# A change to a kernel

A Trainium2 kernel in Tile. Each change is traced through the code before it is run; then its result is given, and at the end why.

## The inputs

From the reference program:

~~~python
D_MODEL = 2048
BATCH = 1
SEQ = 256
DEPTH = 1
GLA_HEADS = 4
GLA_KEY_DIM = D_MODEL // 2
GLA_VAL_DIM = D_MODEL
GLA_HEAD_K = GLA_KEY_DIM // GLA_HEADS
GLA_HEAD_V = GLA_VAL_DIM // GLA_HEADS
GK_RANK = 16
GATE_LOGIT_NORMALIZER = 16.0
GLA_CHUNK = 64
DIFF_HEAD_DIM = 64
DIFF_HEADS = D_MODEL // (2 * DIFF_HEAD_DIM)
DIFF_QK_DIM = DIFF_HEADS * 2 * DIFF_HEAD_DIM
DIFF_VAL_DIM = DIFF_HEADS * 2 * DIFF_HEAD_DIM
Q_BLOCK = 128
SPLIT_SIZES = (
    GLA_KEY_DIM,
    GLA_KEY_DIM,
    GLA_VAL_DIM,
    GLA_VAL_DIM,
    GK_RANK,
    DIFF_QK_DIM,
    DIFF_QK_DIM,
    DIFF_VAL_DIM,
    DIFF_VAL_DIM,
    D_MODEL,
    D_MODEL,
)
N_IN = 4 * GLA_KEY_DIM // 2 + 2 * GLA_VAL_DIM + GK_RANK + 2 * DIFF_QK_DIM + 2 * DIFF_VAL_DIM + 2 * D_MODEL
EPS = 1e-6
kernel_name = "gla_diffattn_gated_hybrid"
_drawn_inputs = setup_inputs
def setup_inputs(seed: int = 0) -> dict:
    key = jax.random.key(seed)
    ks = jax.random.split(key, 13)
    f32 = jnp.float32
    x = jax.random.normal(ks[0], (BATCH, SEQ, D_MODEL), f32)
    pre_norm_g = 1.0 + 0.02 * jax.random.normal(ks[1], (DEPTH, D_MODEL), f32)
    post_norm_g = 1.0 + 0.02 * jax.random.normal(ks[2], (DEPTH, D_MODEL), f32)
    w_in = jax.random.normal(ks[3], (DEPTH, D_MODEL, N_IN), f32) * D_MODEL ** -0.5
    gla_gk_w2 = jax.random.normal(ks[4], (DEPTH, GK_RANK, GLA_KEY_DIM), f32) * GK_RANK ** -0.5
    gla_gk_b = 0.1 * jax.random.normal(ks[5], (DEPTH, GLA_KEY_DIM), f32)
    gla_norm_g = 1.0 + 0.02 * jax.random.normal(ks[6], (DEPTH, GLA_HEAD_V), f32)
    diff_lambda = 0.1 * jax.random.normal(ks[7], (DEPTH, 4, DIFF_HEAD_DIM), f32)
    diff_norm_g = 1.0 + 0.02 * jax.random.normal(ks[8], (DEPTH, 2 * DIFF_HEAD_DIM), f32)
    w_branch_a = jax.random.normal(ks[9], (DEPTH, GLA_VAL_DIM, D_MODEL), f32) * GLA_VAL_DIM ** -0.5
    w_branch_b = jax.random.normal(ks[10], (DEPTH, DIFF_VAL_DIM, D_MODEL), f32) * DIFF_VAL_DIM ** -0.5
    w_out = jax.random.normal(ks[11], (DEPTH, D_MODEL, D_MODEL), f32) * D_MODEL ** -0.5
    return {"x": x, "pre_norm_g": pre_norm_g, "post_norm_g": post_norm_g, "w_in": w_in,
            "gla_gk_w2": gla_gk_w2, "gla_gk_b": gla_gk_b, "gla_norm_g": gla_norm_g,
            "diff_lambda": diff_lambda, "diff_norm_g": diff_norm_g,
            "w_branch_a": w_branch_a, "w_branch_b": w_branch_b, "w_out": w_out}
def setup_inputs(seed=0):
    import zlib
    import numpy as np
    out = dict(_drawn_inputs(seed))
    spreads = {}
    factors = {}
    for name, (base, spread) in spreads.items():
        noise = np.random.default_rng([zlib.crc32(name.encode()), seed]).standard_normal(out[name].shape)
        drawn = base * np.exp(spread * noise) if base else spread * noise
        out[name] = __import__('jax').numpy.asarray(drawn.astype(out[name].dtype))
    for name, factor in factors.items():
        out[name] = (out[name] * factor).astype(out[name].dtype)
    return out
~~~

## The kernel

This version passes the check below. Parts that the changes do not touch are left out, as marked.

~~~python
from contextlib import ExitStack
import concourse.bass as bass
from concourse import mybir
from concourse._compat import with_exitstack
F32 = mybir.dt.float32
F32R = mybir.dt.float32r
BF16 = mybir.dt.bfloat16
U8 = mybir.dt.uint8
AF = mybir.ActivationFunctionType
ALU = mybir.AluOpType
AX = mybir.AxisListType
P = 128
D = 2048
S = 256
KT = D // P
EPS = 1e-6
LAM_INIT = 0.2
LEVELS = (1, 2, 4, 8, 16, 32, 64)
VG = (416, 416, 416, 416, 400)
RANK = 16
AHEAD = 3
PHASE_AHEAD = 4
LANES = 3
X_LOADS = {0: (2, 2), 1: (4, 4), 2: (8, 4), 3: (12, 4)}
ROWS = {"two": 2, "tok": 4, "chan": KT}
WARM = 10
PRODUCTS = (1, 3, 2, 5, 6, 7, 4)
SETS = 10
MERGE = (0, 1, 6, 7)
GLA_GATES = (8, 9)
LEAD = 11
LINKS = {(3, 1): ("a", 0), (2, 0): ("a", 1), (7, 1): ("b", 0), (4, 0): ("b", 1)}
RAWS_AT = ((4, 1, 0), (2, 0, 1), (5, 1, 0))
PAIRS = [(g, pair) for g in range(4) for pair in range(2)]
EARLY = 3
PARTNERED = ((2, 1), (5, 1), (6, 0), (6, 1), (7, 0), (7, 1))
MORE_PARTNERS = ((0, 1, 0), (0, 1, 1), (0, 3, 1), (0, 5, 0))
SPILL_AT = (3, 0, 0)
PACE = {"linear": 1.5, "pairs": 1.75}
BIG = 18
MORE = 16
BRIDGE = 512
PUT_OFF = 6
LATE = (1, 5, 3, 6, 2, 7, 4)
LATE_COLS = ((0, 512), (1536, 1024))
LATE_ORDER = ".....p.p..pp.p.pp.p.p.pp.p.pp" ".pp.pp.p.pp.p.p.pp.p.pp"
BRANCH_COLS = (512, 0)
BRANCH_ORDER = ".p.p.p.p.pp.pp.pp.p.p.p..p"
HALF_SETS = ("ys0", "os0", "os1")
PARTS = ((0, 768, 0), (1024, 1664, 1), (1664, 2048, 0), (768, 1024, 1))
ENDS = ((0, 256, 0), (256, 768, 0), (1536, 2048, 0), (768, 1024, 0))
TURNED = (1024, 1536)
def chunk_plan():
    plan = [("v0", "two", "w_in", [(6144, RANK), (2048, 2 * VG[0] - RANK)])]
    at = 2 * VG[0] - RANK
    for g, n in enumerate(VG[2:]):
        plan.append((f"v{g + 2}", "tok", "w_in", [(2048 + at, n)]))
        at += n
    for hf in range(2):
        for name, base in (("k", 1024), ("q", 0)):
            for c in range(4):
                plan.append((f"{name}{hf}{c}", "chan", "w_in", [(base + 512 * hf + P * c, P)]))
    o = 6144 + RANK
    for s in range(2):
        plan.append((f"set{s}", "set", "w_in", [(o + 10240 + 1024 * s, 1024)]))
    for s in range(2, 6):
        plan.append((f"set{s}", "set", "w_in", [(o + base + 512 * (s - 2), 512) for base in (4096, 6144)]))
    for s in range(2):
        plan.append((f"set{s + 6}", "set", "w_in", [(o + 8192 + 1024 * s, 1024)]))
    for i, s in enumerate(GLA_GATES):
        plan.append((f"set{s}", "set", "w_in", [(4096 + 1024 * i, 1024)]))
    for g in range(4):
        for c in range(4):
            for n, name in enumerate(("dq", "dk")):
                plan.append((f"{name}{g}{c}", "chan", "w_in", [(o + 2048 * n + 512 * g + P * c, P)]))
        for br in range(2):
# ... lines 77 to 83 left out
def tiles_of(n, kind):
    if kind == "set":
        return [(8 * i + 4 * t, 4, 512 * j, 512) for i in range(2) for j in range(2) for t in range(2)]
    if kind == "half":
        return [(4 * i, 4, 512 * j, 512) for i in range(2) for j in range(2)]
    if kind == "late":
        return [(r, 4, 0, n) for r in (8, 12)]
    return [(r, ROWS[kind], 0, n) for r in range(0, KT, ROWS[kind])]
def phase_steps():
    keys = ["v4"] + [f"{name}{hf}{c}" for hf in range(2) for name in ("k", "q") for c in range(4)]
    keys += [f"{name}{g}{c}" for g, pair in PAIRS[:EARLY] for name in ("dq", "dk") for c in (2 * pair, 2 * pair + 1)]
    other = [(key, r, h) for key in keys for r in range(4 if key == "v4" else 1) for h in range(2)]
    slots = [(s, prod, t) for s in range(SETS) for prod in PRODUCTS for t in range(2)]
    mixed = []
    for slot in slots:
        mixed += [("set", *slot, h) for h in range(2)]
        s, prod, t = slot
        for _ in range(((prod, t) in PARTNERED) + (slot in MORE_PARTNERS)):
            mixed.append(other.pop(0))
    return mixed + other
def half_set_steps(name):
    steps = []
    for prod in LATE:
        r = {1: 0, 2: 2}.get(prod)
        steps += [("part", name, prod, h) if r is None else (name, r, h) for h in range(2)]
    return steps
def branch_steps():
    plain = [("y03", r, h) for r in (2, 3) for h in range(2)]
    plain += [(f"y1{g}", r, h) for g in range(2) for r in range(2) for h in range(2)]
    parts = half_set_steps("ys0")
    return [(plain, parts)[n == "p"].pop(0) for n in BRANCH_ORDER]
def late_steps():
    plain = [(f"y1{g}", r, h) for g in (2, 3) for r in range(4) for h in range(2)]
    plain += [(f"o{g}", r, h) for r in range(2) for g in range(2) for h in range(2)]
    parts = half_set_steps("os0") + half_set_steps("os1")
    return [(plain, parts)[n == "p"].pop(0) for n in LATE_ORDER]
@with_exitstack
def hybrid_kernel(ctx: ExitStack, tc, xt, xn, preg, postg, w, w2, gkb, glag, lamv, diffg, ident_d, causal_d, lmask_d, out):
    nc = tc.nc
    pe, act, dve, pool, sp = nc.tensor, nc.scalar, nc.vector, nc.gpsimd, nc.sync
    const = ctx.enter_context(tc.tile_pool(name="const", bufs=1))
    wpool = ctx.enter_context(tc.tile_pool(name="wpool", bufs=3))
    big = ctx.enter_context(tc.tile_pool(name="big", bufs=BIG))
    dram = ctx.enter_context(tc.tile_pool(name="dram", bufs=1, space=bass.MemoryType.DRAM))
    psum = ctx.enter_context(tc.tile_pool(name="psum", bufs=4, space=bass.MemoryType.PSUM))
    joint = ExitStack()
    blocks = joint.enter_context(tc.tile_pool(name="blocks", bufs=2))
    pools = [joint.enter_context(tc.tile_pool(name="first", bufs=2))]
    count = [0]
    def u(shape, name, dtype=F32):
        count[0] += 1
        return big.tile(shape, dtype, tag="u", name=f"{name}_{count[0]}")
    def u2(shape, name, dtype=F32):
        count[0] += 1
        return pools[1].tile(shape, dtype, tag="u2", name=f"{name}_{count[0]}")
    def sm(shape, name, dtype=F32, bufs=2):
        count[0] += 1
        return pools[0].tile(shape, dtype, tag=name, name=f"{name}_{count[0]}", bufs=bufs)
    def t2(shape, name):
        count[0] += 1
        return pools[0].tile(shape, F32, tag="t2", name=f"{name}_{count[0]}", bufs=4 if len(pools) == 1 else 12)
    def spill(t, name):
        count[0] += 1
        d = dram.tile(list(t.shape), t.dtype, name=f"{name}_{count[0]}")
        tc.keep_in_program_order(pool.dma_start(d, t))
        return d
    def fetch(d, name, make, queue=pool):
        t = make(list(d.shape), name, d.dtype)
        tc.keep_in_program_order(queue.dma_start(t, d))
        return t
    def ps(tag):
        count[0] += 1
        return psum.tile([P, 512], F32, tag=tag, name=f"{tag}_{count[0]}")
    def f32(ap):
        return ap.bitcast(F32)
    at = {}
    off = 0
    for key, kind, _, cols in chunk_plan():
        at[key] = []
        for _, rows, _, n in tiles_of(sum(c for _, c in cols), kind):
            at[key].append((off, rows * n))
            off += P * rows * n
    def halves_of(*keys):
        return [(key, r, h) for key in keys for r in range(len(at[key])) for h in range(2)]
    def heads_order(pairs):
        return halves_of(*(f"{name}{g}{c}" for g, pair in pairs for name in ("dq", "dk") for c in (2 * pair, 2 * pair + 1)))
    seq = halves_of("v0", "v2", "v3") + phase_steps()
    seq += heads_order(PAIRS[EARLY:]) + halves_of(*(f"y0{g}" for g in range(4)))[:-4]
    seq += branch_steps() + late_steps() + halves_of("o2", "o3")
# ... lines 173 to 176 left out
    def weights(key, r):
        a, size = at[key][r]
        return w[a : a + P * size].rearrange("(p n) -> p n", p=P), size
    def block(s, i, t):
        return weights(f"set{s}", 2 * i + t)[0]
    def link(s, name, t):
        count[0] += 1
        c = blocks.tile([P, 2048], F32, tag="chain", name=f"{name}_{count[0]}", bufs=6)
        i = (pool if s else sp).dma_start(c, block(s, {"a": 0, "b": 3}[name], t))
        if s:
            tc.keep_in_program_order(i)
        chain[s, name, t] = c
# ... lines 189 to 207 left out
        def accumulate(name, i):
            tc.keep_in_program_order(pool.dma_start(chain[s, name, i][:, c], block(s, 1, i)[:, c], accum_op=ALU.add))
# ... lines 210 to 220 left out
    def part_link(s, name, make=u2):
        first, second = {"b": (3, None), "f": (3, 1), "e": (1, 0)}[name]
        for h in range(2):
            c = slice(1024 * h, 1024 * h + 1024)
            t = chain[s, name, h] = make([P, 1024], f"part_{name}")
            tc.keep_in_program_order(sp.dma_start(t, weights(s, first)[0][:, c]))
            if second is not None:
                tc.keep_in_program_order(pool.dma_start(t, weights(s, second)[0][:, c], accum_op=ALU.add))
# ... lines 229 to 239 left out
    def part_follow(e):
        if e[0] == "part" and e[2] == 5:
            s, h, other = e[1], e[3], chain[e[1], "b", e[3]]
        elif e[0] in HALF_SETS and e[1] == 2:
            s, h = e[0], e[2]
            other = raws[e[0], 2][:, 1024 * h : 1024 * h + 1024]
        else:
            return
        t = chain[s, "e", h]
        dve.tensor_tensor(out=t, in0=t, in1=other, op=ALU.add)
    def load(j):
# ... lines 251 to 254 left out
        if key == "v3" and r == 0:
            for i in range(2):
                link(0, "a", i)
        count[0] += 1
        alive[0] += 1
        raw = raws[key, r] = wpool.tile([P, 2048], F32, tag="raw", name=f"raw_{count[0]}")
# ... lines 261 to 267 left out
    def emit_plain(j, key, r, h):
        n = at[key][r][1] // 2
        if key == "v0":
            if j:
                prep_x(j)
            if 6 <= j < 14:
                square_x(j - 6)
        alive[0] -= h
        return raws[key, r][:, n * h : n * h + n]
    loaded = [0]
    joint_loads = [False]
    joined_stage = [0]
    alive = [0]
    def load_next(done):
        j = max(loaded[0], done)
        while j < len(seq) and not (len(seq[j]) == 3 and seq[j][2] == 0):
            j += 1
        if j < len(seq) and alive[0] < 3:
            load(j)
            loaded[0] = j + 1
    def emit_half():
        j = emitted[0]
        emitted[0] += 1
        e = seq[j]
        while loaded[0] < min(j + 2, len(seq)):
            if len(seq[loaded[0]]) == 3 and seq[loaded[0]][2] == 0:
                load(loaded[0])
            loaded[0] += 1
        joined = e[0] == "set"
        for link_ in part_links.get(e, ()):
            part_link(*link_)
        if e[0] == "part":
            r = chain[e[1], {3: "b", 7: "f"}.get(e[2], "e"), e[3]]
        else:
            r = emit_set(*e[1:]) if joined else emit_plain(j, *e)
        n = r.shape[1]
        if e[0] in ("o2", "o3") and j + 1 < len(seq):
            make = u if e == ("o3", 1, 0) else u2
            hi_t, lo_t = make([P, 1024], "keep", F32R), make([P, 1024], "keep", F32R)
        elif joined_stage[0] and (j - joined_stage[0]) % 4 == 3:
            hi_t, lo_t = u([P, 1024], "hi", F32R), u([P, 1024], "lo", F32R)
        else:
            hi_t = wpool.tile([P, 1024], F32R, tag="hi", name=f"hi_{j}")
            lo_t = wpool.tile([P, 1024], F32R, tag="lo", name=f"lo_{j}")
        fine = 2 if j < 2 else 1
        cuts = [(n * i // fine, n * (i + 1) // fine) for i in range(fine)]
        if j == 0:
            prep_x(0)
            a, b = cuts[0]
            tc.keep_in_program_order(dve.tensor_copy(hi_t[:, a:b], r[:, a:b]))
            a, b = cuts[1]
            tc.keep_in_program_order(act.activation(hi_t[:, a:b], r[:, a:b], AF.Copy))
        for a, b in cuts:
            if j:
                act.activation(hi_t[:, a:b], r[:, a:b], AF.Copy)
            dve.tensor_tensor(out=lo_t[:, a:b], in0=r[:, a:b], in1=f32(hi_t[:, a:b]), op=ALU.subtract)
        if joined:
            follow_set(*e[1:])
        part_follow(e)
        ready[j] = (e, hi_t, lo_t)
    used = [0]
    def take(key):
        j = used[0]
        used[0] += 1
        while emitted[0] < min(j + 1 + (PHASE_AHEAD if joined_stage[0] else AHEAD), len(seq)):
            emit_half()
        e, hi, lo = ready.pop(j)
        assert key in (e, e[0]), (e, key)
        return hi, lo
    xs = [u([P, 2, 2, S], "xs", F32R) for _ in range(8)]
    preg_s = const.tile([P, KT], F32, name="preg_s")
    xraw = [u([P, 4, S], "xraw") for _ in range(4)]
    def load_x(kt, n, queue=sp):
        tc.keep_in_program_order(queue.dma_start(xraw[kt // 4][:, kt % 4 : kt % 4 + n, :], xt[:, kt : kt + n, :]))
    tc.keep_in_program_order(act.dma_start(preg_s, preg))
    load_x(0, 2)
    act.preload_act_table_set("natural_log_exp_and_others")
    def x_ops(kt):
        return xs[kt // 2][:, kt % 2, 0, :], xs[kt // 2][:, kt % 2, 1, :]
    def prep_x(kt):
        i, j = kt // 4, kt % 4
        src = xraw[i][:, j, :]
        g = preg_s[:, kt : kt + 1]
        hi, lo = x_ops(kt)
        for i in (
            act.activation(hi, src, AF.Copy, scale=g),
            dve.scalar_tensor_tensor(out=lo, in0=src, scalar=g, in1=f32(hi), op0=ALU.mult, op1=ALU.subtract),
        ):
            if kt < 2:
                tc.keep_in_program_order(i)
    ssum = t2([P, 512], "ssum")
    def square_x(i):
        src = xraw[i // 2][:, 2 * (i % 2) : 2 * (i % 2) + 2, :].rearrange("p a t -> p (a t)")
        t = t2([P, 512], "xsq") if i else ssum
        tc.keep_in_program_order(act.activation(t, src, AF.Square))
        if i:
            dve.tensor_tensor(out=ssum, in0=ssum, in1=t, op=ALU.add)
    ident = const.tile([P, P], F32, name="ident")
    causal = const.tile([P, 3, P], F32, name="causal")
    lmask = const.tile([P, len(LEVELS) + 2, S], U8, name="lmask")
    gkb_s = const.tile([P, 8], F32, name="gkb_s")
    glag_s = const.tile([P, 4], F32, name="glag_s")
    diffg_s = const.tile([P, 1], F32, name="diffg_s")
    lam_s = sm([P, 4, 64], "lam_s", bufs=1)
    w2_tile = [blocks.tile([P, 8, P], F32, tag="s2h", name="w2_raw", bufs=1).rearrange("p a t -> p (a t)")]
# ... lines 373 to 388 left out
    ones = const.tile([P, P], F32, name="ones")
# ... lines 390 to 393 left out
    for _ in range(WARM):
        pe.matmul(warm[:, :BRIDGE], ones_b[:, :P], ones_b, start=True, stop=True)
    rstd = const.tile([P, 2], F32, name="rstd")
    half_rstd = const.tile([P, 2], F32, name="half_rstd")
    minus_half = const.tile([P, 2], F32, name="minus_half")
    minus_rstd = const.tile([P, 2], F32, name="minus_rstd")
    const.tile([P, 22], F32, name="margin")
    rstd_bc = const.tile([P, S], F32, name="rstd_bc")
    neg_lam = const.tile([P, 1], F32, name="neg_lam")
    neg_scale = const.tile([P, 2, 2], F32, name="neg_scale")
    score_scale = const.tile([P, 2], F32, name="score_scale")
    gla_eps = const.tile([P, 2], F32, name="gla_eps")
    neg_diffg = const.tile([P, 1], F32, name="neg_diffg")
    neg_half = const.tile([P, 8], F32, name="neg_half")
    pool.memset(neg_half, -0.5)
    def rsqrt(dst, src):
        pool.tensor_tensor(out=dst, in0=src, in1=neg_half[:, : src.free_size()], op=ALU.pow)
# ... lines 411 to 426 left out
    def norm_row():
        bank = ps("bg")
        for b in range(2):
            diag = sm([P, P], "diag")
            dve.tensor_scalar(out=diag, in0=ident, scalar1=rstd[:, b : b + 1], scalar2=None, op0=ALU.mult)
            pe.matmul(bank[:, P * b : P * b + P], ones, diag, start=True, stop=True)
        dve.tensor_copy(rstd_bc, bank[:, :S])
    def lam():
        late = tc.keep_in_program_order
        prod = sm([P, 2, 64], "lamp", bufs=1)
        for i in range(2):
            late(dve.tensor_tensor(out=prod[:, i, :], in0=lam_s[:, 2 * i, :], in1=lam_s[:, 2 * i + 1, :], op=ALU.mult))
        dots = sm([P, 2], "lamd", bufs=1)
        dve.tensor_reduce(out=dots, in_=prod, op=ALU.add, axis=AX.X)
        late(act.activation(dots, dots, AF.Exp))
        dve.tensor_scalar(out=neg_lam, in0=dots[:, 1:2], scalar1=dots[:, 0:1], scalar2=-LAM_INIT, op0=ALU.subtract, op1=ALU.add)
        dve.tensor_scalar(out=diffg_s, in0=diffg_s, scalar1=1.0 - LAM_INIT, scalar2=None, op0=ALU.mult)
        dve.tensor_scalar(out=neg_diffg, in0=diffg_s, scalar1=-1.0, scalar2=None, op0=ALU.mult)
    def x_pair(kt):
        return xs[kt // 2][:, kt % 2].rearrange("p i t -> p (i t)")
    tasks = []
    ts, heads = {}, {}
    DONE = object()
    done = set()
    latest = [None]
    eager = set()
    def advance(some):
        with tc.issue_after(latest[0]):
            for task in some:
                r = next(task, DONE)
                (eager.add if r == "go" else eager.discard)(task)
                if r is DONE:
                    tasks.remove(task)
    def pump(n=1):
        advance(tasks[:n])
    def pump_eager():
        advance([task for task in tasks[:2] if task in eager])
    beat = [0.0]
    def tick(part):
        if pinned[0] or not ts:
            return
        beat[0] += part
        pace = PACE["pairs" if "out" in done else "linear"]
        if beat[0] > pace - 0.01:
            beat[0] -= pace
            pump(LANES)
    def product(out, pairs, first, last, **kw):
        for n, (lhs, rhs) in enumerate(pairs):
            i = pe.matmul(out, lhs, rhs, start=first and n == 0, stop=last and n == len(pairs) - 1, **kw)
        return i.ins
# ... lines 477 to 496 left out
    def mm(*args, **kw):
        i = pe.matmul(*args, **kw)
        return tc.keep_in_program_order(i) if pinned[0] else i
    def half_tile(banks, n, q, ops, hi, lo, begin=0):
        for w, parts in ((hi, (0, 1)), (lo, (0,))):
            for j in range(2):
                kt = 2 * q + j
                a = ops(kt)
                for b in range(2):
                    for part in parts:
                        first, last = kt == begin and w is hi and part == 0, kt == KT - 1 and w is lo
                        i = mm(banks[b][:, :n], a[part][:, P * b : P * b + P], w[:, n * j : n * j + n], start=first, stop=last)
            latest[0] = i.ins
            tick(2 / 3 if w is hi else 1 / 3)
    def token_major(key, n, ops, step=1, upto=KT // 2):
        banks = [ps("mm"), ps("mm")]
        for q in range(upto):
            half_tile(banks, n, q, ops, *take(key))
            if not ts:
                pump(step)
        return banks
# ... lines 518 to 532 left out
    def channel_major(key):
        o = ps("mm")
        for h in range(2):
            half_channel(o, h, *take(key))
        return o[:, :S], o[:, S:]
    def gate(bank, b, dst):
        act.activation(dst, bank, AF.Silu, scale=rstd[:, b : b + 1])
    def split_out(bank, hi, lo, gain):
        act.activation(hi, bank, AF.Copy, scale=gain)
        dve.scalar_tensor_tensor(out=lo, in0=bank, scalar=gain, in1=f32(hi), op0=ALU.mult, op1=ALU.subtract)
    vh, vl = [None] * 4, [None] * 4
    vspill = [None] * 4
    lr = const.tile([P, 2, P], F32, name="lr")
    pool.memset(lr, 0.0)
    ones_r = const.tile([P, P], F32R, name="ones_r")
    def lend(tag, name, dtype=F32):
        count[0] += 1
        return blocks.tile([P, 8, P], dtype, tag=tag, name=f"{name}_{count[0]}", bufs=1).rearrange("p a t -> p (a t)")
    def forget_gate():
        w2_raw = w2_tile[0]
        w2_s = lend("s2l", "w2_s", F32R)
        top = lend("r3h", "w2h", F32R)
        r = slice(64, P)
        late = tc.keep_in_program_order
        late(act.activation(w2_s[:64, :], w2_raw[:64, :], AF.Copy))
        late(act.activation(top[r, :], w2_raw[r, :], AF.Copy))
        late(dve.tensor_tensor(out=w2_s[r, :], in0=w2_raw[r, :], in1=f32(top[r, :]), op=ALU.subtract))
        yield
        bank = ps("bg")
        for b in range(2):
            pe.transpose(bank[:, P * b : P * b + P], lr[:, b, :], ident)
        top = t2([P, 512], "lrh").bitcast(F32R)
        lrt = sm([P, S], "lrt", F32R, bufs=1)
        act.activation(top[:, :S], bank[:, :S], AF.Copy)
        for i in (0, 64):
            act.activation(lrt[i : i + 32, :], bank[i : i + 32, :S], AF.Copy)
            r = slice(i + 32, i + 64)
            dve.tensor_tensor(out=lrt[r, :], in0=bank[r, :S], in1=f32(top[r, :S]), op=ALU.subtract)
        yield
        gp.extend(u([P, 2, 4, P], "gp") for _ in range(2))
        for hf in range(2):
            for c in range(2):
                bank = ps("bg")
                for i in range(2):
                    ct = 4 * hf + 2 * c + i
                    o = bank[:, S * i : S * i + S]
                    pe.matmul(o, w2_s[:, P * ct : P * ct + P], lrt, start=True, stop=True)
                for i in range(2):
                    ct = 4 * hf + 2 * c + i
                    act.activation(gp[hf][:, :, 2 * c + i, :], bank[:, S * i : S * i + S].rearrange("p (b t) -> p b t", b=2), AF.Identity, bias=gkb_s[:, ct : ct + 1])
            yield
        e = [lend(tag, "e") for tag in ("r3h", "r3l")]
        z = [t.rearrange("p b c t -> p (b c t)") for t in gp]
        for hf in range(2):
            act.activation(e[hf], z[hf], AF.Abs)
            yield
            act.activation(e[hf], e[hf], AF.Exp, scale=-1.0)
            yield
        for hf in range(2):
            act.activation(e[hf], e[hf], AF.Ln, bias=1.0)
            yield
            dve.scalar_tensor_tensor(out=z[hf], in0=z[hf], scalar=0.0, in1=e[hf], op0=ALU.min, op1=ALU.subtract)
        gp[:] = [spill(t, "gp") for t in gp]
        done.add("gate")
    gp = []
    def evacuate(start, banks, n, lo):
        c0 = start
        while lo < n:
            h, c = c0 // 512, c0 % 512
            m = min(n - lo, 512 - c)
            if c == 0:
                vh[h], vl[h] = u([P, 2, 512], "vh", F32R), u([P, 2, 512], "vl", F32R)
            for b in range(2):
                src, r = banks[b][:, lo : lo + m], rstd[:, b : b + 1]
                hi = vh[h][:, b, c : c + m]
                act.activation(hi, src, AF.Copy, scale=r)
# ... lines 609 to 613 left out
    def first_groups(banks):
        for g in range(2):
            evacuate(VG[0] * g - RANK * g, banks[g], VG[0], RANK * (1 - g))
            if g == 0:
                for b in range(2):
                    for i in range(4):
                        act.activation(lr[:, b, 32 * i : 32 * i + RANK], banks[0][b][:, :RANK], AF.Copy, scale=rstd[:, b : b + 1])
    sums = {}
    put_off = []
    def sum_operands():
# ... lines 624 to 629 left out
        for n in range(2):
            count[0] += 1
            temps.append(blocks.tile([P, 2, 8, P], F32, tag="chain", name=f"temp_{count[0]}", bufs=6))
        r1, s2, s4 = (temps[n // 2][:, n % 2] for n in range(3))
        def part(i, j, q):
            return xraw[2 * j + q][:, :, P * i : P * i + P]
        def rows(t, q):
            return t[:, 4 * q : 4 * q + 4]
        def split(name, t):
            hi, lo = (blocks.tile([P, 8, P], F32R, tag=f"{name}{e}", name=f"{name}{e}", bufs=1) for e in "hl")
            act.activation(hi, t, AF.Copy)
            dve.tensor_tensor(out=lo, in0=t, in1=f32(hi), op=ALU.subtract)
            sums[name] = hi, lo
# ... lines 643 to 653 left out
        def last_sum():
            r3 = temps[1][:, 1]
            for q in range(2):
                dve.tensor_tensor(out=rows(r3, q), in0=part(0, 0, q), in1=part(1, 0, q), op=ALU.subtract)
            split("r3", r3)
        put_off.append(last_sum)
    def late():
        norm_row()
        yield
        lam()
        yield
# ... lines 665 to 676 left out
    def head_part(t, o, o2, scaled):
        act.activation(t, o2, AF.Copy)
        dve.tensor_tensor(out=t, in0=o, in1=t, op=ALU.add)
        if scaled:
            dve.tensor_tensor(out=t, in0=t, in1=rstd_bc, op=ALU.mult)
    def split_spill(t):
        hi = t2([P, 2, S], "dh")
        act.activation(hi.bitcast(F32R), t, AF.Copy)
        dve.tensor_tensor(out=t, in0=t, in1=hi, op=ALU.subtract)
        return spill(hi, "dh"), spill(t, "dl")
    def others():
# ... lines 688 to 694 left out
        for hf in range(2):
            for name in ("k", "q"):
                part = u([P, 2, 4, P], name)
                for c in range(4):
                    o = ps("bg")
                    for h in range(2):
                        half_channel(o, h, *take(f"{name}{hf}{c}"))
                        if h:
# ... lines 703 to 708 left out
                            if c == 3:
                                ts[name, hf] = spill(part, name)
                        yield
        for g, pair in PAIRS[:EARLY]:
# ... lines 713 to 723 left out
    def operand(prod, kt):
        if prod in (1, 2, 4):
            i, j = {1: (0, 0), 2: (0, 1), 4: (1, 1)}[prod]
            return [t[:, P * i : P * i + P] for t in x_ops(8 * j + kt)]
        return [t[:, kt, :] for t in sums[{3: "s4", 5: "r1", 6: "s2", 7: "r3"}[prod]]]
    owed = []
    def settle_owed():
        while owed:
            n, t, name = owed.pop(0)
            gspill[n] = spill(t, name)
# ... lines 734 to 738 left out
        def right_done(b):
            dst = halves["r"][:, b, :]
            if s in MERGE:
                act.activation(dst, dst, AF.Tanh, scale=minus_half[:, b : b + 1])
            else:
                act.activation(dst, dst, AF.Silu, scale=minus_rstd[:, b : b + 1])
        def left_done(b, src):
            if s in MERGE:
                act.activation(halves["l"][:, b, :], src, AF.Tanh, scale=half_rstd[:, b : b + 1])
            elif s in GLA_GATES:
                gate(src, b, halves["l"][:, b, :])
            else:
                act.activation(halves["l"][:, b, :], src, AF.Copy, scale=rstd[:, b : b + 1])
# ... lines 752 to 773 left out
                        elif prod in (1, 5):
                            kept[prod] = t2([P, 512], f"p{prod}")
                            act.activation(kept[prod], out, AF.Copy)
                        if prod == 5:
                            kept[3] = t2([P, 512], "p35")
                            dve.tensor_tensor(out=kept[3], in0=bank[3], in1=kept[5], op=ALU.add)
                        if prod == 6:
                            halves["r"] = u([P, 2, 512], "gr")
                            with tc.high_priority(offset=100):
                                dve.tensor_tensor(out=halves["r"][:, 0, :], in0=x, in1=kept[3], op=ALU.add)
                            right_done(0)
                        if prod == 2:
                            halves["l"] = u([P, 2, 512], "gl")
                            if not seeded:
                                dve.tensor_tensor(out=halves["l"][:, 0, :], in0=out, in1=kept[1], op=ALU.add)
                            left_done(0, out if seeded else halves["l"][:, 0, :])
                        if prod == 7:
                            with tc.high_priority(offset=100):
                                dve.tensor_tensor(out=halves["r"][:, 1, :], in0=x, in1=kept[5], op=ALU.add)
                            right_done(1)
                            owed.append((2 * s + 1, halves["r"], "gr"))
                        if prod == 4:
                            left_done(1, x)
                            owed.append((2 * s, halves["l"], "gl"))
                            if s + 1 == SETS:
                                settle_owed()
                    yield
    sets = (step for s in range(SETS) for step in block_products(s))
    rest = others()
    pinned[0] = joint_loads[0] = True
    joined_stage[0] = emitted[0]
    fetched = []
    for n, step in enumerate(phase_steps()):
        if n == PUT_OFF:
            put_off.pop()()
        if step == ("set", SETS - 1, 7, 1, 0):
            for hf in range(2):
                fetched.append([fetch(ts[name, hf], name, u) for name in ("q", "k")])
                gp[hf] = fetch(gp[hf], "gp", u)
        next(sets if step[0] == "set" else rest)
    for gen in (sets, rest):
        assert next(gen, DONE) is DONE
    pinned[0] = joint_loads[0] = False
    joined_stage[0] = 0
    joint.close()
    more = ctx.enter_context(tc.tile_pool(name="more", bufs=MORE))
    pools[:] = ctx.enter_context(tc.tile_pool(name="small", bufs=2)), more
    att = [None, None]
    def view(t, off, *dims):
        base = t[:, 0:1] if len(t.shape) == 2 else t.rearrange("p a b c -> p (a b c)")[:, 0:1]
        return bass.AP(base.tensor, base.offset + off, [list(base.ap[0])] + [list(d) for d in dims])
    def gla_scores(hf):
        q, k = fetched[hf]
        if hf:
            yield
        pre = gp[hf]
        aall = u2([P, 3, 2, P], "att")
        a = aall[:, :2]
        ah, al = u2([P, 3, 2, P], "ath", F32R), u2([P, 3, 2, P], "atl", F32R)
        att[hf] = ah, al
        flat3 = "p a h t -> p (a h t)"
        es, eh, el = aall.rearrange(flat3), ah.rearrange(flat3), al.rearrange(flat3)
        pairs = "p (g i t) -> p g i t"
        def add_pairs(dst, src, n):
            dst = dst.rearrange("p (g t) -> p g t", t=n)
            src = src.rearrange(pairs, i=2, t=n)
            dve.tensor_tensor(out=dst, in0=src[:, :, 0, :], in1=src[:, :, 1, :], op=ALU.add)
        flat4 = "p b c t -> p (b c t)"
        own = u2([P, 2, 4, P], "own")
        dve.tensor_tensor(out=own, in0=q, in1=k, op=ALU.mult)
        add_pairs(es[:, :512], own.rearrange(flat4), P)
        decay = u2([P, 1024], "decay")
        act.activation(decay, pre.rearrange(flat4), AF.Exp, scale=1.0 / 16.0)
        yield
        dve.tensor_tensor(out=q, in0=q, in1=decay.rearrange("p (b c t) -> p b c t", b=2, c=4), op=ALU.mult)
        total = pre.rearrange(flat4)
        yield
        for n, m in enumerate(LEVELS):
            segs = 256 // m
# ... lines 853 to 904 left out
    for hf in range(2):
        tasks.append(gla_scores(hf))
    oah, oal = [None] * 4, [None] * 4
    def gla_out():
        back = {}
        def bring(n):
            back[n] = [fetch(d, "vback", u) for d in vspill[n]]
        def weigh(n):
            hf, h = n // 2, n % 2
# ... lines 914 to 931 left out
        def turn_heads(hf, j):
            bank = ps("bg")
            for h in range(2):
                for b in range(2):
                    pe.transpose(bank[:, P * (2 * h + b) : P * (2 * h + b) + P], gates[2 * hf + h][:, b, P * j : P * j + P], ident)
            i = 2 * hf + j // 2
            hi = oah[i][:, j % 2].rearrange("p h t -> p (h t)")
            lo = oal[i][:, j % 2].rearrange("p h t -> p (h t)")
            split_out(bank, hi, lo, glag_s[:, j : j + 1])
# ... lines 941 to 963 left out
    def place(t, d, m, h):
        tc.keep_in_program_order(sp.dma_start(f32(t[64 * h : 64 * h + 64, m]), d[64 * m : 64 * m + 64]))
    scoring = {}
    waiting = [(g, pair) for g in range(4) for pair in range(2)]
    def diff_lane(n):
# ... lines 969 to 979 left out
        def ask():
            if waiting:
                ahead.append(waiting.pop(0))
                missing.extend(("q", "kh", "kl"))
        def arrive():
            if not missing or (*ahead[0], "dk") not in heads:
# ... lines 986 to 1022 left out
        def combine(w):
            z, prob = w["z"], w["prob"]
            c = sm([P, 2], "c", bufs=2)
            dve.reciprocal(out=c, in_=z[:, 2:4])
            dve.scalar_tensor_tensor(out=c, in0=z[:, 0:2], scalar=neg_lam, in1=c, op0=ALU.mult, op1=ALU.mult)
            for b in range(2):
                lo, up = cuts[b]
                dve.scalar_tensor_tensor(out=prob[0][:, lo:up], in0=prob[1][:, lo:up], scalar=c[:, b : b + 1], in1=prob[0][:, lo:up], op0=ALU.mult, op1=ALU.add)
        def turned(w):
            bank = ps("bg")
            for i in range(3):
                pe.transpose(bank[:, P * i : P * i + P], w["prob"][0][:, P * i : P * i + P], ident)
            w["wt"] = w["prob"][1]
            act.activation(w["wt"], bank[:, :384], AF.Copy)
# ... lines 1037 to 1057 left out
        def scaled(w):
            for b in range(2):
                act.activation(w["out"][:, b, :], w["out"][:, b, :], AF.Copy, scale=w["scale"][:, b : b + 1])
# ... lines 1061 to 1099 left out
        while ahead:
# ... lines 1101 to 1114 left out
            if g not in values:
                values[g] = [fetch(gspill[2 * g + 4 + i], name, u, sp) for i, name in enumerate(("dv", "ub"))]
            yield
            scores(two)
# ... lines 1119 to 1135 left out
    tasks.append(gla_out())
    tasks.extend(diff_lane(n) for n in range(2))
    def half_sums(copies, to):
        one, two = copies
        a11, a21, a12, a22 = (t[:, :, P * i : P * i + P] for t in (one, two) for i in range(2))
        def split(name, t):
            hi, lo = (t2([P, 4, P], f"{name}{x}") for x in "hl")
            to[name] = hi.bitcast(F32R), lo.bitcast(F32R)
            act.activation(to[name][0], t, AF.Copy)
            dve.tensor_tensor(out=to[name][1], in0=t, in1=hi, op=ALU.subtract)
# ... lines 1146 to 1156 left out
    for n in range(4):
        gates.append(fetch(gspill[2 * GLA_GATES[0] + n], "ua", u2))
    def diff_heads(g, pair):
        for name in ("dq", "dk"):
            t = t2([P, 2, S], name)
            for c in range(2):
                head_part(t[:, c, :], *channel_major(f"{name}{g}{2 * pair + c}"), name == "dk")
            heads[g, pair, name] = split_spill(t)
    def a_ops(kt):
        h, j = kt // 4, kt % 4
        i = 2 * (h // 2) + j // 2
        return oah[i][:, j % 2, h % 2, :], oal[i][:, j % 2, h % 2, :]
    def b_ops(kt):
        return obh[kt // 4][:, kt % 4, :], obl[kt // 4][:, kt % 4, :]
# ... lines 1171 to 1176 left out
    def first_merged(g, banks):
        for b in range(2):
            t = parts_a[g][:, b, :]
            with tc.high_priority(offset=100):
                dve.scalar_tensor_tensor(out=t, in0=t, scalar=1.0, in1=banks[b], op0=ALU.add, op1=ALU.mult)
    for g in range(4):
        parts_a.append(fetch(m0[g], "part", u))
        banks = token_major(f"y0{g}", 512, a_ops, LANES, 4 if g == 3 else 8)
        if g < 3:
            first_merged(g, banks)
    gb = []
    def settle(q):
        while not {("pair", q // 2, pair) for pair in range(2)} <= done:
            pump(LANES)
# ... lines 1191 to 1194 left out
        for _ in range({0: 3}.get(g, 2)):
# ... lines 1196 to 1213 left out
    def merged(g, banks):
        for b in range(2):
            t, src = gb[g][:, b, :], banks[b]
            if g < 2:
                src = ycell(b, g)
                dve.tensor_tensor(out=src, in0=banks[b], in1=src, op=ALU.add if 512 * g == BRANCH_COLS[0] else ALU.subtract)
            dve.scalar_tensor_tensor(out=t, in0=t, scalar=1.0, in1=src, op0=ALU.add, op1=ALU.mult)
            dve.tensor_tensor(out=t, in0=t, in1=parts_a[g][:, b, :], op=ALU.add)
        tasks.append(turn(g))
    yc = []
    def ycell(b, g):
        return yc[b][:, 512 * g : 512 * g + 512]
    pg, xres, yg = [], [], {}
    def m_ops(kt):
        return mh[kt // 4][:, kt % 4, :], ml[kt // 4][:, kt % 4, :]
    def cell(b, g):
        if (b, g // 2) not in yg:
            yg[b, g // 2] = u([P, 1024], "yg")
        return yg[b, g // 2][:, 512 * (g % 2) : 512 * (g % 2) + 512]
    ssq = sm([P, 2, 5], "ossq", bufs=1)
    def left(g):
        return any(512 * g == cols[0] for cols in LATE_COLS)
    def square(b, bank, n, i):
        junk = sm([P, 512], "junk", BF16, bufs=1)
        act.activation(junk[:, :n], bank, AF.Square, accum_out=ssq[:, b, i : i + 1])
    def total(b, g, bank, i=None):
        t = cell(b, g)
        tc.keep_in_program_order(dve.tensor_tensor(out=t, in0=bank, in1=t, op=ALU.add if left(g) else ALU.subtract))
        if i is not None:
            square(b, t, 512, i)
            gain(b, t, 512 * g, 512)
        return t
    def gain(b, src, lo, n):
        c = slice(lo % 1024, lo % 1024 + n)
        return dve.tensor_tensor(out=yg[b, lo // 1024][:, c], in0=src, in1=pg[lo // 1024][:, c], op=ALU.mult)
    def subtotal(b, parts):
        r = sm([P, 1], "or", bufs=2)
        dve.tensor_reduce(out=r, in_=ssq[:, b, :parts], op=ALU.add, axis=AX.X)
        dve.tensor_scalar(out=r, in0=r, scalar1=1.0 / D, scalar2=EPS, op0=ALU.mult, op1=ALU.add)
        return r
    def root(b, bank, n, r):
        junk = sm([P, 512], "junk", BF16, bufs=1)
        last = sm([P, 1], "olast", bufs=2)
        act.activation(junk[:, :n], bank, AF.Square, accum_out=last)
        tc.keep_in_program_order(dve.scalar_tensor_tensor(out=r, in0=last, scalar=1.0 / D, in1=r, op0=ALU.mult, op1=ALU.add))
        rsqrt(r, r)
    def send(b, r, parts):
        for lo, up, queue in parts:
            c = slice(lo % 1024, lo % 1024 + up - lo)
            t, x = yg[b, lo // 1024][:, c], xres[b][lo // 1024][:, c]
            tc.keep_in_program_order(dve.scalar_tensor_tensor(out=t, in0=t, scalar=r, in1=x, op0=ALU.mult, op1=ALU.add))
            (sp, act)[queue].dma_start(out[P * b : P * b + P, lo:up], t)
    def half_operand(ops, to, prod, kt):
        if prod in (1, 2, 4):
            i, j = {1: (0, 0), 2: (0, 1), 4: (1, 1)}[prod]
            return [t[:, P * i : P * i + P] for t in ops(4 * j + kt)]
        name = {3: "s4", 5: "r1", 6: "s2", 7: "r3"}[prod]
        while name not in to:
            pump(LANES)
        return [t[:, kt, :] for t in to[name]]
    held = {}
    def half_set(s, ops, to, place, cols):
        x, y, z = ps("bg"), None, None
        left_g, right_g = (c // 512 for c in cols)
        kept = {}
        for prod in LATE:
            if prod == 5:
                y = ps("bg")
            if prod == 2:
                z = ps("bg")
            out = {5: y, 3: y, 2: z}.get(prod, x)
            for h in range(2):
                r = {1: 0, 2: 2}.get(prod)
                hi, lo = take(("part", s, prod, h) if r is None else (s, r, h))
                for w, parts in ((hi, (0, 1)), (lo, (0,))):
                    for j in range(2):
                        kt = 2 * h + j
                        a = half_operand(ops, to, prod, kt)
                        for part in parts:
                            first = prod in (1, 5, 2) and kt == 0 and w is hi and part == 0
                            last = kt == 3 and w is lo
                            i = mm(out, a[part], w[:, 512 * j : 512 * j + 512], start=first, stop=last, skip_group_check=True)
                latest[0] = i.ins
                if h:
                    if prod in (1, 5, 3):
                        kept[prod] = t2([P, 512], f"p{prod}")
                        act.activation(kept[prod], out, AF.Copy)
                    if prod == 6:
                        with tc.high_priority(offset=100):
                            dve.tensor_tensor(out=place(0, right_g), in0=x, in1=kept[3], op=ALU.add)
                    if prod == 2:
                        dve.tensor_tensor(out=place(0, left_g), in0=z, in1=kept[1], op=ALU.add)
                    if prod == 7:
                        with tc.high_priority(offset=100):
                            dve.tensor_tensor(out=place(1, right_g), in0=x, in1=kept[5], op=ALU.add)
                    if prod == 4:
                        if s != "os1":
                            act.activation(place(1, left_g), x, AF.Copy)
                        else:
                            held["x"] = x
                            act.activation(cell(1, left_g)[:, :256], x[:, :256], AF.Copy)
                yield
    def late_plain():
        for g in (2, 3):
            banks = [ps("mm"), ps("mm")]
            for q in range(8):
                half_tile(banks, 512, q, b_ops, *take(f"y1{g}"))
                if g == 2 and q == 3:
                    for i in (2, 3):
                        gb.append(fetch(gspill[i], "gateb", u))
                if put_off and q == 0:
                    put_off.pop()()
                if q == 7 and g == 2:
                    put_off.append(lambda banks=banks: merged(2, banks))
                elif q == 7:
                    merged(g, banks)
                yield
        pg.extend(u([P, 1024], "pg") for _ in range(2))
        for i in range(2):
            sp.dma_start(pg[i], postg[1024 * i : 1024 * i + 1024].partition_broadcast(P))
        pairs = [[ps("mm"), ps("mm")] for _ in range(2)]
        for r in range(2):
            for g in range(2):
                for h in range(2):
                    half_tile(pairs[g], 512, 4 + 2 * r + h, m_ops, *take(f"o{g}"), begin=8)
                    if r and h:
                        for b in range(2):
                            total(b, g, pairs[g][b], g)
                    yield
    def branch_plain(banks):
        for q in range(4, 8):
            half_tile(banks, 512, q, a_ops, *take("y03"))
            yield
        first_merged(3, banks)
        for g in range(2):
            banks = [ps("mm"), ps("mm")]
            for q in range(4, 8):
                settle(q)
                half_tile(banks, 512, q, b_ops, *take(f"y1{g}"), begin=8)
                if g == 0 and q == 5:
                    for i in range(2):
                        gb.append(fetch(gspill[i], "gateb", u))
                whole.append(banks) if q == 7 else None
                yield
    whole = []
    yc.extend(u([P, 1024], "yc") for _ in range(2))
    parts, plain = half_set("ys0", b_ops, ob_sums, ycell, BRANCH_COLS), branch_plain(banks)
    pinned[0] = True
    for n, step in enumerate(branch_steps()):
        next(parts if step[0] in ("part", "ys0") else plain)
        if step == ("part", "ys0", 7, 1):
            merged(0, whole[0])
        if n % 3 == 2 or {"lane0", "lane1"} <= done:
            pump(LANES if len(tasks) > 1 else 1)
    pinned[0] = False
    for gen in (parts, plain):
        assert next(gen, DONE) is DONE
    merged(1, whole[1])
    def late_sums():
        while not {("turn", 0), ("turn", 1)} <= done:
            yield
        yield from half_sums(turned_f32, late)
    tasks.append(late_sums())
    parts = (step for s in range(2) for step in half_set(f"os{s}", m_ops, late, cell, LATE_COLS[s]))
    plain = late_plain()
    pinned[0] = True
    for step in late_steps():
        if step[0] in ("part", *HALF_SETS):
            next(parts)
        else:
            next(plain)
            pump(1 if ("turn", 1) in done else 2)
    pinned[0] = False
    for gen in (parts, plain):
        assert next(gen, DONE) is DONE
    while tasks:
        pump()
    kept = {2: [], 3: []}
    for g in (2, 3):
        bank = ps("mm")
        for q in range(4, 8):
            kept[g].append(take(f"o{g}"))
# ... lines 1396 to 1446 left out
def kernel(**inputs):
# ... lines 1448 to 1457 left out
    for _, kind, src, cols in chunk_plan():
        m = np.concatenate([mats[src][:, c : c + n] for c, n in cols], axis=1)
        t = m.reshape(KT, P, m.shape[1]).transpose(1, 0, 2)
        for r, rows, c, n in tiles_of(m.shape[1], kind):
            pieces.append(np.ascontiguousarray(t[:, r : r + rows, c : c + n]).reshape(-1))
    w = np.concatenate(pieces)
# ... lines 1464 to 1467 left out
    for n, m in enumerate(LEVELS):
        for b in range(2):
            for c, t in enumerate(t for t in range(P) if (t // m) % 2 == 1 - b):
                ok = i // m == t // m + (1 if b else -1)
                for h in range(2):
                    lmask[:, n, 128 * b + 64 * h + c] = ok
    eye = np.eye(P, dtype=f)
    for r in range(2):
        lmask[:, len(LEVELS) + r] = np.concatenate([eye, eye], axis=1)
    arrays = {
# ... lines 1478 to 1486 left out
        "diffg": np.ascontiguousarray(a["diff_norm_g"][0].reshape(P, 1)),
        "ident": np.eye(P, dtype=f),
        "causal": causal,
        "lmask": lmask,
    }
    nc = bacc.Bacc("TRN2", target_bir_lowering=False, num_devices=1, dynamic_dma_scratch_size=4096)
    args = [nc.dram_tensor(f"in_{n}_dram", v.shape, mybir.dt.from_np(v.dtype), kind="ExternalInput").ap() for n, v in arrays.items()]
    args.append(nc.dram_tensor("out_0_dram", (S, D), F32, kind="ExternalOutput").ap())
# ... lines 1495 to 1499 left out
~~~

## The check

Each version is built for the chip and then run in the instruction-level simulator with its race detector on. The run must end, and the outputs must be finite and agree with the reference within bounds. A version can fail by a data race, a semaphore race, a deadlock, NaN or inf, wrong values, a read of memory that it has not written, or a refusal by the build. The simulator fills memory that was never written with NaN and refuses most reads of bytes that still belong to an earlier tile. Tile gives a tile its slot at its first write; tiles of one tag take their slots in the order in which the code first writes them, while other ready work may be reordered; a deadlock over slots is found when the kernel is built.

## Change 1, to the kernel above

~~~diff
--- before.py
+++ after.py
@@ -37,7 +37,8 @@
 MORE_PARTNERS = ((0, 1, 0), (0, 1, 1), (0, 3, 1), (0, 5, 0))
 SPILL_AT = (3, 0, 0)
 PACE = {"linear": 1.5, "pairs": 1.75}
-BIG = 18
+BIG = 16
+SPARE = 2
 MORE = 16
 BRIDGE = 512
 PUT_OFF = 6
@@ -124,6 +125,7 @@
     const = ctx.enter_context(tc.tile_pool(name="const", bufs=1))
     wpool = ctx.enter_context(tc.tile_pool(name="wpool", bufs=3))
     big = ctx.enter_context(tc.tile_pool(name="big", bufs=BIG))
+    spare = ctx.enter_context(tc.tile_pool(name="spare", bufs=SPARE))
     dram = ctx.enter_context(tc.tile_pool(name="dram", bufs=1, space=bass.MemoryType.DRAM))
     psum = ctx.enter_context(tc.tile_pool(name="psum", bufs=4, space=bass.MemoryType.PSUM))
     joint = ExitStack()
@@ -133,6 +135,9 @@
     def u(shape, name, dtype=F32):
         count[0] += 1
         return big.tile(shape, dtype, tag="u", name=f"{name}_{count[0]}")
+    def u3(shape, name, dtype=F32):
+        count[0] += 1
+        return spare.tile(shape, dtype, tag="u3", name=f"{name}_{count[0]}")
     def u2(shape, name, dtype=F32):
         count[0] += 1
         return pools[1].tile(shape, dtype, tag="u2", name=f"{name}_{count[0]}")
@@ -305,7 +310,7 @@
             make = u if e == ("o3", 1, 0) else u2
             hi_t, lo_t = make([P, 1024], "keep", F32R), make([P, 1024], "keep", F32R)
         elif joined_stage[0] and (j - joined_stage[0]) % 4 == 3:
-            hi_t, lo_t = u([P, 1024], "hi", F32R), u([P, 1024], "lo", F32R)
+            hi_t, lo_t = u3([P, 1024], "hi", F32R), u3([P, 1024], "lo", F32R)
         else:
             hi_t = wpool.tile([P, 1024], F32R, tag="hi", name=f"hi_{j}")
             lo_t = wpool.tile([P, 1024], F32R, tag="lo", name=f"lo_{j}")
@@ -569,7 +574,7 @@
             r = slice(i + 32, i + 64)
             dve.tensor_tensor(out=lrt[r, :], in0=bank[r, :S], in1=f32(top[r, :S]), op=ALU.subtract)
         yield
-        gp.extend(u([P, 2, 4, P], "gp") for _ in range(2))
+        gp.extend(u3([P, 2, 4, P], "gp") for _ in range(2))
         for hf in range(2):
             for c in range(2):
                 bank = ps("bg")
@@ -809,7 +814,7 @@
         if step == ("set", SETS - 1, 7, 1, 0):
             for hf in range(2):
                 fetched.append([fetch(ts[name, hf], name, u) for name in ("q", "k")])
-                gp[hf] = fetch(gp[hf], "gp", u)
+                gp[hf] = fetch(gp[hf], "gp", u3)
         next(sets if step[0] == "set" else rest)
     for gen in (sets, rest):
         assert next(gen, DONE) is DONE
@@ -1356,7 +1361,7 @@
                 whole.append(banks) if q == 7 else None
                 yield
     whole = []
-    yc.extend(u([P, 1024], "yc") for _ in range(2))
+    yc.extend(u3([P, 1024], "yc") for _ in range(2))
     parts, plain = half_set("ys0", b_ops, ob_sums, ycell, BRANCH_COLS), branch_plain(banks)
     pinned[0] = True
     for n, step in enumerate(branch_steps()):
~~~

### Trace

1. The diff, hunk by hunk.
 - Constants: `BIG` goes from 18 to 16 and `SPARE = 2` is new.
 - A pool `spare` with 2 bufs is entered right after `big`, before `dram`, `psum` and the `joint` stack.
 - `u3` is a new helper, tag `"u3"` in `spare`. It has its own tag and the same name counter.
 - `emit_half`: in the joined stage, every fourth half now takes its `hi_t` and `lo_t` (F32R, [P, 1024]) from `u3`.
 - `forget_gate`: the two `gp` tiles [P, 2, 4, P] come from `u3`.
 - Main loop, at step `("set", SETS - 1, 7, 1, 0)`: the two fetched `gp` tiles come from `u3`, while q and k stay on `u`.
 - `yc`: two [P, 1024] tiles from `u3`, late in the branch stage.

2. Space and legality. Each tile is 1024 elements of 4 bytes, so 4096 bytes per partition. Before: 18 × 4096 = 73728 bytes in `big`. After: 16 × 4096 + 2 × 4096 = 73728 bytes. The sum is unchanged and no new operand kind appears, because the dtypes, shapes and engines are the same as before. Nothing here can make the build run out of room.

3. Names. `u3` is defined before `emit_half`, `forget_gate`, the main loop and `yc` use it. `fetch(gp[hf], "gp", u3)` calls `make(list(d.shape), name, d.dtype)`, which fits the signature of `u3`. This closes.

4. Which tiles share the two u3 slots, in code order? The printed users are the `gp` pair of `forget_gate`, the hi/lo pairs of the joined stage, the fetched `gp` pair, a possible hi/lo pair after it, and the `yc` pair. Each group is a full pair, so at any time only one group can hold slots. A group must therefore be fully read before the next group's first write, and those last reads must not depend on that next group.

5. Length of the phase. `other` holds v4: 4 rows × 2 = 8; k and q: 16 keys × 2 = 32; three early pairs: 3 × 4 keys × 2 = 24. The total is 64. `mixed` holds 10 × 7 × 2 slots × 2 halves = 280 set steps, plus partners 10 × 6 + 4 = 64. So `other` is used up exactly and N = 344 steps.

6. Position of the fetch. After the slot (9, 7, 1) come one partner step and the two slots of product 4. The tail is therefore 337 = `(9,7,1,0)`, 338 = `(9,7,1,1)`, 339 = partner, 340 to 343 = the four halves of product 4. The fetch runs at n = 337, before `next(sets)`.

7. Which halves use `u3`? Let J0 be the index of the phase's first step in `seq`. Before the stage, `take` emits up to `j + 1 + AHEAD`, so `emitted` is J0 + 3 and `joined_stage[0]` is J0 + 3 (lines of `first_joint` are unseen, but step 8 does not depend on the exact base). Halves at base + 3, 7, 11 and so on use u3. First trip: step 6 takes both slots. That is sound, though with less overlap. A middle trip, steps 170 and 174, works the same way.

8. Last trips. With `PHASE_AHEAD` = 4, the take at step n emits up to J0 + n + 4. Before the take at 337, halves up to 340 are emitted, and takes 337 to 343 emit halves 341 to 347. That is seven consecutive indices, so at least one meets the `% 4 == 3` test for any base. With base J0 + 3 the hits are 342 (offset 339) and 346 (offset 343). `joined_stage[0]` is set to 0 only after the loop, so the test is live for both, and `seq` continues past 343 with `heads_order`.

9. The order on tag u3 is then: pair of half 338 (offset 335), fetched `gp[0]` and `gp[1]`, pair of half 342, pair of half 346. Do the fetched `gp` tiles get free before half 342 needs slots? Their readers are in `gla_scores`: `pre = gp[hf]`, `act.activation(decay, pre...)` and `total = pre.rearrange(flat4)`. Those tasks are appended only after the loop and after `joint.close()`.

10. Could the scheduler run those reads early, as ready work? `decay` is written in `u2`, which is `pools[1]`, the pool `more`. That pool is opened after `joint.close()`, with 16 × 4096 = 65536 bytes. The joint stack held `blocks`, with 6 chain tiles of 8192 bytes plus the operand tiles, and `first`. The new pools are opened on the space given back, whose tiles include the sum operands and the chains that product 4 and product 7 of set 9 still read. The exact layout is not printed. The read of `gp` also stands behind `own`, another `u2` tile, in the tag's first-write order.

11. The loop. Half 342 is `("set", 9, 4, 1, 0)`. Its `hi_t` write waits for a u3 slot, held by `gp[0]` or `gp[1]`. Its matmul belongs to set 9 and is pinned by `mm`, so the later pinned matmuls stand behind it; the blocked write itself reads a chain of the joint pool for product 4, so the joint pool's last readers cannot finish. `gp` is released only after all its reads in `gla_scores`, whose outputs need the memory of that joint pool. Each side waits on the other. Before the change the `gp` tiles merely took two of 18 slots, and the hi/lo pair found others.

12. Remaining places. The `forget_gate` pair stays alive across many yields; whether a u3 half is emitted in between depends on when that task is pumped, which unseen lines decide. If so it may be a second instance of the same fault. The `yc` pair comes after `joined_stage[0] = 0` and its only earlier rival is the fetched `gp`, whose readers are earlier in the code, so it adds nothing. Every handover of a slot waits on its release, so no race or stale read arises.

13. Weighing. The fault of steps 8 to 11 holds two slots with tiles whose readers come after a third and fourth tile's needed use. It does not depend on the schedule's luck, and it is met when slots are assigned at build time. The forecast is a deadlock over the u3 slots.

Verdict before the run: it deadlocks (chance of passing: 4 in 100).

### Result

The version deadlocked.

~~~text
DeadlockException: Deadlock detected!
Tile hi_536_5707 (needed by I-5709, InstActivation from kernel.py::327) is waiting for a slot of tag 'u3' of pool 'spare' (bufs=2); all of that tag's slots are held by gp_531_5687, gp_534_5693.
Tile raw_570_5925 (needed by I-5926, InstDMACopy from kernel.py::268) is waiting for a slot of tag 'raw' of pool 'wpool' (bufs=3); all of that tag's slots are held by raw_541_5759, raw_544_5781, raw_559_5863.
Tile hi_381_5865 (needed by I-5867, InstActivation from kernel.py::327) is waiting for a slot of tag 'hi' of pool 'wpool' (bufs=3); all of that tag's slots are held by hi_375_5719, hi_379_5783, hi_380_5832.
If the tiles on a line above must be live at the same time, raise bufs= for their tag or give some of them another tag.
  line 1500, in kernel: with tile.TileContext(nc) as tc:
~~~

## Trying a fix

Steps 8 to 11 found this fault: `hi_536_5707` is the `hi_t` of their half 342, and `gp_531_5687` and `gp_534_5693` are the fetched `gp` pair holding both `u3` slots. The lines on `raw` and `hi` likely follow from it. Halves emitted after the fetch need another tag.

~~~diff
--- before.py
+++ after.py
@@ -311,5 +311,6 @@
             hi_t, lo_t = make([P, 1024], "keep", F32R), make([P, 1024], "keep", F32R)
         elif joined_stage[0] and (j - joined_stage[0]) % 4 == 3:
-            hi_t, lo_t = u3([P, 1024], "hi", F32R), u3([P, 1024], "lo", F32R)
+            make = u if fetched else u3
+            hi_t, lo_t = make([P, 1024], "hi", F32R), make([P, 1024], "lo", F32R)
         else:
             hi_t = wpool.tile([P, 1024], F32R, tag="hi", name=f"hi_{j}")
~~~

Halves 342 and 346 now take `u` slots. There `xs` holds 8, the fetched q and k 4, and the set's `gl` and `gr` 2, so one pair brings `big` to exactly 16; the second pair reuses a released one. Space is unchanged. The remaining risk lies after `joint.close()`: once `gp` is read, `spare` idles until `yc`, while left-out lines may need more than 16 `u` slots. A hidden deadlock there is quite possible. Chance of passing: 57 in 100.

The patched version passed the check.

The run confirms that the order builds once halves 342 and 346 draw from `u`, and nothing was run on a chip. The patch cures the fault and gives up a part of the change, since these two pairs share `big` again. "Halves emitted after the fetch need another tag" is too strong: fetching the `gp` pair behind them is another place. The count of 16 leans on left-out lines, such as where `settle_owed` is called, and the run does not prove it.

## Why change 1 failed

Tiles of one tag take slots in the order of their first writes in the code, as the section on the check says, so when all of the tag's slots are held, a holder must be able to finish its reads before a later request that other work needs. Here the readers of the fetched `gp` pair stand in `gla_scores`, appended after the loop. Why they cannot run first is not named: likely their `u2` outputs lie in `more`, opened after `joint.close()`. In the passing kernel `u` had 18 slots for all these tiles.

On a chip. The build stops while the instructions are being ordered, so no program exists and nothing reaches a chip.

The trace in hindsight. The forecast was right, by the real cause. Steps 8 and 9 decided it.

Step 12 is false in "its only earlier rival is the fetched `gp`": by step 9 the pairs of halves 342 and 346 also come before `yc`. Step 4 is too strong in "at any time only one group can hold slots": each tile is released by itself, so the next group's first tile can take the slot of `hi_t` while `lo_t` is still being read. The forecast does not rest on it, because the message shows both slots held by the `gp` pair.

Steps 10 and 11 rest partly on an unprinted layout; the message gives the holders, not the wait behind them. Step 7's base, said to lean on unseen lines, fits the message. With 32 halves before the phase, half 342 is absolute half 374, and by their numbers `hi_536_5707` comes shortly before `hi_375_5719`, the `wpool` tile of the next half.

Step 12's doubt about the `forget_gate` pair is settled: the patched version keeps that pair on `u3` and builds, as it keeps `yc`.

To carry over. When tiles are moved from a large shared tag to a small one of their own, list every first write on the new tag in code order, including prefetched halves emitted steps ahead. Then check that each holder's last read can run before the request that needs its slot, above all where the readers are appended after a loop that still requests slots.
